# A change to a kernel

A Trainium2 kernel in raw Bass. Each change is traced through the code before it is run; then its result is given, and at the end why.

## The inputs

From the reference program:

~~~python
D_MODEL = 1024
BATCH = 1
SEQ = 1024
DEPTH = 2
DEC_BATCH = 8
DEC_SEQ = 8
PAST_LEN = 2048
PAGE_SIZE = 128
F32 = jnp.float32
N_EVEN = (DEPTH + 1) // 2
N_ODD = DEPTH // 2
GLA_HEADS = 4
GLA_DK = 64
GLA_DV = 128
GLA_GATE_RANK = 16
GLA_TAU = 16.0
GLA_CHUNK = 16
DSA_HEADS = 8
DSA_KV_HEADS = 2
DSA_GROUP = DSA_HEADS // DSA_KV_HEADS
HEAD_DIM = 64
IDX_HEADS = 8
IDX_DIM = 64
DSA_TOPK = 256
DSA_QBLOCK = 128
SWA_HEADS = 16
SWA_KV_HEADS = 4
SWA_GROUP = SWA_HEADS // SWA_KV_HEADS
WINDOW = 128
ROPE_THETA = 150000.0
D_FF = -(-8 * D_MODEL // (3 * 256)) * 256
ALPHA = (2.0 * DEPTH) ** 0.25
BETA = (8.0 * DEPTH) ** -0.25
LN_EPS = 1e-5
RMS_EPS = 1e-6
EVEN_COLS = (GLA_HEADS * GLA_DK, GLA_HEADS * GLA_DK, GLA_HEADS * GLA_DV, GLA_HEADS * GLA_DV, GLA_GATE_RANK,
             DSA_HEADS * HEAD_DIM, DSA_KV_HEADS * HEAD_DIM, DSA_KV_HEADS * HEAD_DIM,
             IDX_HEADS * IDX_DIM, IDX_DIM, IDX_HEADS)
EVEN_MIX = GLA_HEADS * GLA_DV + DSA_HEADS * HEAD_DIM
def setup_inputs(seed: int = 0) -> dict:
    key = jax.random.key(seed)
    ks = iter(jax.random.split(key, 32))
    nrm = lambda shape, scale: jax.random.normal(next(ks), shape, F32) * scale
    n_pages = PAST_LEN // PAGE_SIZE
    n_used = DEC_BATCH * n_pages
    n_pool = n_used + (n_used + 3) // 4
    perm = jax.random.permutation(next(ks), n_pool)
    page_table = perm[:n_used].reshape(DEC_BATCH, n_pages).astype(jnp.int32)
    return {
        "x_prompt": nrm((BATCH, SEQ, D_MODEL), 1.0),
        "x_sample": nrm((DEC_BATCH, DEC_SEQ, D_MODEL), 1.0),
        "cache_k": nrm((N_EVEN, n_pool, PAGE_SIZE, DSA_KV_HEADS, HEAD_DIM), 1.0),
        "cache_v": nrm((N_EVEN, n_pool, PAGE_SIZE, DSA_KV_HEADS, HEAD_DIM), 1.0),
        "cache_idx": nrm((N_EVEN, n_pool, PAGE_SIZE, IDX_DIM), 1.0),
        "state_gla": nrm((N_EVEN, DEC_BATCH, GLA_HEADS, GLA_DK, GLA_DV), 1.0),
        "state_swa_k": nrm((N_ODD, DEC_BATCH, WINDOW, SWA_KV_HEADS, HEAD_DIM), 1.0),
        "state_swa_v": nrm((N_ODD, DEC_BATCH, WINDOW, SWA_KV_HEADS, HEAD_DIM), 1.0),
        "page_table": page_table,
        "w_in_even": nrm((N_EVEN, D_MODEL, sum(EVEN_COLS)), D_MODEL ** -0.5),
        "gla_gate_w2": nrm((N_EVEN, GLA_GATE_RANK, GLA_HEADS * GLA_DK), GLA_GATE_RANK ** -0.5),
        "gla_gate_b": nrm((N_EVEN, GLA_HEADS * GLA_DK), 0.1),
        "gla_norm_g": 1.0 + nrm((N_EVEN, GLA_DV), 0.02),
        "w_out_even": nrm((N_EVEN, EVEN_MIX, D_MODEL), EVEN_MIX ** -0.5 * BETA),
        "w_in_odd": nrm((N_ODD, D_MODEL, sum(ODD_COLS)), D_MODEL ** -0.5),
        "swa_sinks": nrm((N_ODD, SWA_HEADS), 1.0),
        "w_out_odd": nrm((N_ODD, ODD_MIX, D_MODEL), ODD_MIX ** -0.5 * BETA),
        "ffn_w_gu": nrm((DEPTH, D_MODEL, 2 * D_FF), D_MODEL ** -0.5),
        "ffn_w_down": nrm((DEPTH, D_FF, D_MODEL), D_FF ** -0.5 * BETA),
        "ln_g": 1.0 + nrm((DEPTH, 2, D_MODEL), 0.02),
        "ln_b": nrm((DEPTH, 2, D_MODEL), 0.02),
    }
def setup_inputs(seed=0):
    import zlib
    import numpy as np
    out = dict(_drawn_inputs(seed))
    spreads = {}
    factors = {'gla_norm_g': 31.054,
     'swa_sinks': 8.0,
     'cache_k': 4.07,
     'cache_v': 3.288,
     'cache_idx': 3.466}
    for name, (base, spread) in spreads.items():
        noise = np.random.default_rng([zlib.crc32(name.encode()), seed]).standard_normal(out[name].shape)
        drawn = base * np.exp(spread * noise) if base else spread * noise
        out[name] = __import__('jax').numpy.asarray(drawn.astype(out[name].dtype))
    for name, factor in factors.items():
        out[name] = (out[name] * factor).astype(out[name].dtype)
    return out
~~~

## The kernel

This version passes the check below. Parts that the changes do not touch are left out, as marked.

~~~python
from contextlib import ExitStack
import math
import concourse.bass as bass
from concourse import mybir
ALU = mybir.AluOpType
ACT = mybir.ActivationFunctionType
AX_X = mybir.AxisListType.X
F32 = mybir.dt.float32
BF16 = mybir.dt.bfloat16
I32 = mybir.dt.int32
U8 = mybir.dt.uint8
P = 128
# ... lines 13 to 15 left out
NS = DEC_BATCH * DEC_SEQ
# ... lines 17 to 21 left out
GLA_H, DK, DV, TAU = 4, 64, 128, 16.0
HD = 64
W_GQ, W_GK, W_GV, W_GR, W_GG, W_DQ, W_DK, W_DV, W_IQ, W_IK, W_IW, W_END = (
    0, 256, 512, 1024, 1536, 1552, 2064, 2192, 2320, 2832, 2896, 2904)
C_GQ, C_GK, C_GV, C_GR, C_DQ, C_IQ, C_GG, C_DK, C_DV, C_IK, C_IW, C_END = (
# ... lines 27 to 33 left out
def by_group(start):
    return [((g * 2 + kv) * HD, start + (kv * 4 + g) * HD, HD) for g in range(4) for kv in range(2)]
# ... lines 36 to 38 left out
def in_projection(nc, st, x_tile, w, chunks, XT, dest, stores, tag, load_x):
# ... lines 40 to 44 left out
    with ExitStack() as ctx:
# ... lines 46 to 48 left out
        ps = ctx.enter_context(nc.psum_tensor(f"{tag}_ps", [P, 8, 512], F32))
# ... lines 50 to 56 left out
        with nc.Block() as block:
# ... lines 58 to 78 left out
            def _(pe):
                if load_x:
                    for i in range(TILES):
                        r = rows(i)
                        pe.wait_ge(x_in[i % 2], 16 * (i // 2 + 1))
                        for h in range(2):
# ... lines 85 to 87 left out
                            for k in range(4):
                                kk = 4 * h + k
                                last = nc.tensor.transpose(ps[:, j % 8, k * P:k * P + r],
                                                           xbuf[0:r, i % 2, kk * P:(kk + 1) * P], st.ident[0:r, 0:r])
# ... lines 92 to 143 left out
def gla(nc, st, A, C, O, H, Hs):
    NL = 8
    with ExitStack() as ctx:
# ... lines 147 to 164 left out
        ps = ctx.enter_context(nc.psum_tensor("gla_ps", [P, 8, 512], F32))
# ... lines 166 to 192 left out
        with nc.Block() as block:
# ... lines 194 to 214 left out
            def _(pe):
                def front_transposes(i):
# ... lines 217 to 221 left out
                    for p in range(2):
                        nc.tensor.transpose(tr[:, p * P:p * P + r], T[0:r, C_GQ + p * P:C_GQ + (p + 1) * P], st.ident[0:r, 0:r])
                        nc.tensor.transpose(tr[:, (2 + p) * P:(2 + p) * P + r], T[0:r, C_GK + p * P:C_GK + (p + 1) * P], st.ident[0:r, 0:r])
                    nc.tensor.transpose(gg_ps[0:16, 0:r], T[0:r, C_GG:C_GG + 16], st.ident[0:r, 0:r]).then_inc(t_done, 1)
# ... lines 226 to 248 left out
                for i in range(TILES):
# ... lines 250 to 253 left out
                    for p in range(2):
                        last = nc.tensor.transpose(misc[0:r, p * P:(p + 1) * P], kin[:, p, 0:r], st.ident[:, :])
# ... lines 256 to 274 left out
                    for h in range(GLA_H):
# ... lines 276 to 280 left out
                        else:
                            last = nc.tensor.matmul(o_of(h, r), oT[:, h % 2, h // 2, :], st.ident[:, :],
# ... lines 283 to 371 left out
            def _(dve):
# ... lines 373 to 437 left out
                def decay_state(i, state, b):
                    dec = decs[:, i % 2]
                    for h in range(GLA_H):
                        c0 = (h // 2) * 256 + (h % 2) * DV
                        ins = nc.vector.scalar_tensor_tensor(
                            out=state[half(h), h // 2, :], in0=state[half(h), h // 2, :],
                            scalar=dec[half(h), h // 2, b:b + 1], in1=misc[half(h), c0:c0 + DV],
# ... lines 445 to 495 left out
AS = HD ** -0.5
IWS = 512.0 ** -0.5
def dsa_prompt(nc, st, A, C, O, H, Hs, XT):
# ... lines 499 to 527 left out
    with ExitStack() as ctx:
# ... lines 529 to 532 left out
        rel = sb("rel", [P, 4, 512])
# ... lines 534 to 539 left out
        Pb, PT = sb("P", [P, 2, SEQ]), sb("PT", [P, 2, NT, P])
        mx, nm, sm, rs = sb("mx", [P, 2]), sb("nm", [P, 2]), sb("sm", [P, NH]), sb("rs", [P, NH])
        ps = ctx.enter_context(nc.psum_tensor("dsa_ps", [P, 8, 512], F32))
# ... lines 543 to 550 left out
        with nc.Block() as block:
# ... lines 552 to 556 left out
            def _(pe):
                def bank7(u):
# ... lines 559 to 561 left out
                    if u[0] == "iq":
                        for g in range(4):
                            last = nc.tensor.transpose(ps[:, 7, g * P:(g + 1) * P], T[:, C_IQ + g * P:C_IQ + (g + 1) * P], st.ident[:, :])
                    elif u[0] == "keys":
                        nc.tensor.transpose(ps[:, 7, 0:P], T[:, C_DK:C_DK + P], st.ident[:, :])
                        last = nc.tensor.transpose(ps[:, 7, P:2 * P], T[:, C_IK:C_IK + P], st.ident[:, :])
                    elif u[0] == "q":
                        for g in range(4):
                            last = nc.tensor.transpose(ps[:, 7, g * P:(g + 1) * P], T[:, C_DQ + g * P:C_DQ + (g + 1) * P], st.ident[:, :])
# ... lines 571 to 591 left out
                def transpose_probs(i, n):
                    a = i * NH + n
                    pe.wait_ge(e_done, a + 1)
                    for c in range(ptg(i)):
# ... lines 596 to 600 left out
                        for j in range(4 * c, min(4 * c + 4, i + 1)):
                            last = nc.tensor.transpose(ps[:, 4 + gn % 2, (j % 4) * P:(j % 4 + 1) * P],
                                                       Pb[:, a % 2, j * P:(j + 1) * P], st.ident[:, :])
                        last.then_inc(pt_done, 1)
                def values(i, n):
# ... lines 606 to 610 left out
                    for j in range(i + 1):
                        last = nc.tensor.matmul(ps[:, 6, h * HD:(h + 1) * HD], PT[:, a % 2, j, :],
                                                H[:, j, C_DV + kv * HD:C_DV + (kv + 1) * HD],
# ... lines 614 to 618 left out
                for i in range(NT):
# ... lines 620 to 629 left out
                    for k in range(KD):
                        c0 = C_GR + k * P if k < 4 else C_DQ + (k - 4) * P
                        last = nc.tensor.transpose(ps[:, 4 + k // 4, (k % 4) * P:(k % 4 + 1) * P],
                                                   T[:, c0:c0 + P], st.ident[:, :])
# ... lines 634 to 636 left out
            def _(act):
                def bank7(u):
# ... lines 639 to 647 left out
                    else:
# ... lines 649 to 651 left out
                        nc.scalar.activation(rel[:, d % 4, 0:n], ps[:, 7, 0:n], ACT.Relu).then_inc(p7_read, 1)
# ... lines 653 to 679 left out
            def _(dve):
                link = chained(dve, dch)
                dve.wait_ge(cin, 16)
                link(nc.vector.tensor_copy(identb[:, :], st.ident[:, :]))
# ... lines 684 to 686 left out
                def add_dots(u):
# ... lines 688 to 693 left out
                    if h == 0:
                        nc.vector.tensor_scalar(part, rel[:, d % 4, 0:n], iws[:, h:h + 1], None, ALU.mult).then_inc(dots_added, 1)
                    else:
                        dve.wait_ge(dots_added, d)
                        nc.vector.scalar_tensor_tensor(out=part, in0=rel[:, d % 4, 0:n], scalar=iws[:, h:h + 1], in1=part,
# ... lines 699 to 729 left out
                for i in range(NT):
# ... lines 731 to 748 left out
                    for kv in range(2):
                        ins = nc.vector.tensor_tensor(
                            T[:, C_DQ + kv * 256:C_DQ + (kv + 1) * 256].rearrange("p (g d) -> p g d", g=4),
                            ps[:, 6, kv * 256:(kv + 1) * 256].rearrange("p (g d) -> p g d", g=4),
                            rs[:, kv::2].unsqueeze(2).to_broadcast([P, 4, HD]), ALU.mult)
                    ins.then_inc(y_done, 1)
                dve.wait_ge(y_done, NT)
PAGES = 16
PAST = PAGES * P
LK = PAST + DEC_SEQ
CHUNKS = [(0, 512), (512, 512), (1024, 512), (1536, 512), (2048, 8)]
def dsa_sample(nc, st, A, C, O, Hs, XT):
    NB, NP_ = DEC_BATCH, DEC_BATCH // 2
# ... lines 762 to 764 left out
    with ExitStack() as ctx:
        sb = lambda n, s, d=F32: ctx.enter_context(nc.sbuf_tensor(f"smp_{n}", s, d))
        sem = lambda n: st.sem(f"smp_{n}")
        pages = sb("pages", [1, NB * PAGES], I32)
        idxp, ikT = sb("idxp", [P, 2, PAGES, HD]), sb("ikT", [HD, 2, LK])
        iqT, ikn = sb("iqT", [HD, NB, 8, DEC_SEQ]), sb("ikn", [HD, NS])
        rel = sb("rel", [NS, 2, 512])
        iwd = sb("iwd", [NS, NB])
        gat, gw = sb("gat", [NS, NB, NS]), sb("gw", [NS, NB, NS])
        sc, wk, m8 = sb("sc", [NS, LK]), sb("wk", [NS, LK]), sb("m8", [NS, 8])
        bias = sb("bias", [NS, LK], BF16)
        c8 = sb("c8", [NS, 8])
        spf, spb = sb("spf", [NS, NP_, P]), sb("spb", [NS, NP_, P], BF16)
        qz, KnT = sb("qz", [P, NB, 2, 4, DEC_SEQ]), sb("KnT", [P, NS])
        Kp, KT = sb("Kp", [P, 2, PAGES, P]), sb("KT", [P, 2, LK])
        Vp, Vn = sb("Vp", [P, 4, PAGES, P]), sb("Vn", [DEC_SEQ, NB, P])
        Pb, PT = sb("P", [P, LK]), sb("PT", [P, PAGES + 1, P])
        mx, nm, sm, rs = sb("mx", [P, 1]), sb("nm", [P, 1]), sb("sm", [P, 1]), sb("rs", [P, 1])
        yq = sb("yq", [P, NP_, HD])
        ps = ctx.enter_context(nc.psum_tensor("smp_ps", [P, 8, 512], F32))
        flat = ps[:, 0:5, :].rearrange("p b n -> p (b n)")
        cin, pin = sem("const_in"), sem("page_table_in")
        ix_in = [sem("index_pages0"), sem("index_pages1")]
        k_in, v_in = [sem("k_pages0"), sem("k_pages1")], [sem(f"v_pages{k}") for k in range(4)]
        w_out, w_in, vn_in = sem("iw_out"), sem("iw_in"), sem("v_new_in")
        h_t, h_c = sem("heads_transposed"), sem("heads_copied")
        it_done, it_copied = sem("index_transposed"), sem("index_copied")
        dt_done, dt_relu, sum_done = sem("dots"), sem("relu"), sem("summed")
        gw_done, b_done = sem("weights_ready"), sem("bias_ready")
        kt_done, kt_copied = sem("k_transposed"), sem("k_copied")
        s_done, m_done, e_done, pt_done, pt_copied = (sem("scores"), sem("max"), sem("probs"), sem("p_transposed"),
                                                      sem("p_copied"))
        o_done, y_done, y_out, y_in, yt_done, yt_copied = (sem("o"), sem("y"), sem("y_out"), sem("y_in"),
                                                           sem("yT"), sem("yT_copied"))
        dch, ach = sem("dve_step"), sem("act_step")
        zeroed = sem("qz_zeroed")
        def load_pages(eng, b, cache, dst, slot, landed):
            with eng.Fori(0, PAGES) as j:
                page = eng.value_load(pages[0:1, bass.ds(j + b * PAGES, 1)], min_val=0, max_val=n_pool - 1)
                src = cache[bass.ds(page, 1)]
                src = src.rearrange("o p k d -> (o p) (k d)") if len(src.shape) == 4 else src.rearrange("o p d -> (o p) d")
                eng.dma_start(dst[:, slot, bass.ds(j, 1), :].rearrange("p o c -> p (o c)"), src).then_inc(landed, 16)
        with nc.Block() as block:
            @block.sync
            def _(sp):
                sp.dma_start(pages[:, :], A["page_table"].rearrange("(o a) b -> o (a b)", o=1)).then_inc(pin, 16)
                sp.dma_start(scr_w, Hs[0:NS, C_IW:C_IW + 8]).then_inc(w_out, 16)
                for dst, src in ((gat[:, :, :], C["gather"]), (c8[:, :], C["causal8"]), (spf[:, :, :], C["spread"])):
                    sp.dma_start(dst, src).then_inc(cin, 16)
                sp.wait_ge(pin, 16)
                sp.wait_ge(w_out, 16)
                for h in range(8):
                    sp.dma_start(iwd[8 * h:8 * h + 8, :], bass.AP(scr_w.tensor, h, [[8, 8], [64, 8]]),
                                 allow_slow_non_contiguous=True).then_inc(w_in, 16)
                for b in range(NB):
                    sp.dma_start(Vn[:, b, :], Hs[8 * b:8 * b + 8, C_DV:C_DV + P]).then_inc(vn_in, 16)
                for b in range(NB):
                    if b >= 2:
                        sp.wait_ge(it_done, 4 * (b - 1))
                    load_pages(sp, b, A["cache_idx"][0], idxp, b % 2, ix_in[b % 2])
                for b in range(NB):
                    if b >= 2:
                        sp.wait_ge(kt_done, 4 * (b - 1))
                    load_pages(sp, b, A["cache_k"][0], Kp, b % 2, k_in[b % 2])
            @block.gpsimd
            def _(pool):
                pool.wait_ge(pin, 16)
                for b in range(4):
                    load_pages(pool, b, A["cache_v"][0], Vp, b % 4, v_in[b % 4])
                for p in range(NP_):
                    pool.wait_ge(y_done, p + 1)
                    for b2 in range(2):
                        pool.dma_start(bass.AP(scr_y.tensor, (2 * p + b2) * DEC_SEQ * 512, [[HD, 8], [512, DEC_SEQ], [1, HD]]),
                                       yq[64 * b2:64 * b2 + 64, p, :]).then_inc(y_out, 16)
                        if p + 2 < NP_:
                            load_pages(pool, 2 * p + 4 + b2, A["cache_v"][0], Vp, (2 * p + b2) % 4, v_in[(2 * p + b2) % 4])
                pool.wait_ge(y_out, 32 * NP_)
                pool.dma_start(Hs[0:NS, C_DQ:C_DQ + 512], scr_y).then_inc(y_in, 16)
                pool.wait_ge(y_in, 16)
            @block.tensor
            def _(pe):
                I64 = st.ident[0:NS, 0:NS]
                for h in range(8):
                    nc.tensor.transpose(ps[0:HD, 0, h * NS:(h + 1) * NS], Hs[0:NS, C_IQ + h * HD:C_IQ + (h + 1) * HD], I64)
                nc.tensor.transpose(ps[0:HD, 1, 0:NS], Hs[0:NS, C_IK:C_IK + HD], I64)
                nc.tensor.transpose(ps[:, 1, NS:2 * NS], Hs[0:NS, C_DK:C_DK + P], I64)
                for g in range(4):
# ... lines 852 to 884 stand in the diff
                    for q in range(4):
                        g = 4 * b + q
                        if g >= 2:
                            pe.wait_ge(kt_copied, g - 1)
                        for j in range(4):
                            last = nc.tensor.transpose(ps[:, 5 + g % 2, j * P:(j + 1) * P], Kp[:, s, 4 * q + j, :], st.ident[:, :])
                        last.then_inc(kt_done, 1)
                pe.wait_ge(dt_relu, 5 * NB)
                for p in range(NP_):
                    if p >= 1:
                        pe.wait_ge(pt_copied, 5 * p)
                    keys_T(2 * p)
                    keys_T(2 * p + 1)
                    pe.wait_ge(kt_copied, 8 * (p + 1))
                    if p == 0:
                        pe.wait_ge(b_done, 1)
                    else:
                        pe.wait_ge(e_done, p)
                    for c, (c0, n) in enumerate(CHUNKS):
                        nc.tensor.matmul(ps[:, c, 0:n], spb[:, p, :], bias[:, c0:c0 + n], start=True, stop=False)
                        for b2 in range(2):
                            last = nc.tensor.matmul(ps[64 * b2:64 * b2 + 64, c, 0:n],
                                                    qz[:, 2 * p + b2, :, :, :].rearrange("d v g q -> d (v g q)"),
                                                    KT[:, b2, c0:c0 + n], start=False, stop=True)
                    last.then_inc(s_done, 1)
                    pe.wait_ge(e_done, p + 1)
                    for c in range(5):
                        g = 5 * p + c
                        if g >= 2:
                            pe.wait_ge(pt_copied, g - 1)
                        for j in range(4 * c, min(4 * c + 4, PAGES + 1)):
                            n = P if j < PAGES else DEC_SEQ
                            last = nc.tensor.transpose(ps[0:n, 5 + g % 2, (j % 4) * P:(j % 4 + 1) * P],
                                                       Pb[:, j * P:j * P + n], st.ident[:, :])
                        last.then_inc(pt_done, 1)
                    pe.wait_ge(pt_copied, 5 * (p + 1))
                    pe.wait_ge(vn_in, 16 * NB)
                    if p >= 1:
                        pe.wait_ge(y_done, p)
                    for b2 in range(2):
                        vs = (2 * p + b2) % 4
                        pe.wait_ge(v_in[vs], 16 * PAGES * (p // 2 + 1))
                        r = slice(64 * b2, 64 * b2 + 64)
                        for j in range(PAGES):
                            nc.tensor.matmul(ps[r, 7, 0:P], PT[:, j, r], Vp[:, vs, j, :], start=(j == 0), stop=False)
                        last = nc.tensor.matmul(ps[r, 7, 0:P], PT[0:DEC_SEQ, PAGES, r], Vn[:, 2 * p + b2, :], start=False, stop=True)
                    last.then_inc(o_done, 1)
                pe.wait_ge(y_in, 16)
                for k in range(KD):
                    c0 = C_GR + k * P if k < 4 else C_DQ + (k - 4) * P
                    last = nc.tensor.transpose(ps[:, 0, k * NS:(k + 1) * NS], Hs[0:NS, c0:c0 + P], I64)
                last.then_inc(yt_done, 1)
            @block.scalar
            def _(act):
                act.wait_ge(h_t, 1)
                nc.scalar.copy(iqT[:, :, :, :].rearrange("d b h q -> d h b q"),
                               ps[0:HD, 0, :].rearrange("d (h b q) -> d h b q", h=8, b=NB)).then_inc(h_c, 1)
                nc.scalar.copy(ikn[:, :], ps[0:HD, 1, 0:NS]).then_inc(h_c, 1)
                nc.scalar.copy(KnT[:, :], ps[:, 1, NS:2 * NS]).then_inc(h_c, 1)
                act.wait_ge(zeroed, 1)
                for kv in range(2):
                    hf = slice(64 * kv, 64 * kv + 64)
                    nc.scalar.copy(qz[hf, :, kv, :, :].rearrange("d b g q -> d g b q"),
                                   ps[hf, 2, 0:4 * NS].rearrange("d (g b q) -> d g b q", g=4, b=NB)).then_inc(h_c, 1)
                act.wait_ge(h_c, 5)
                for b in range(NB):
                    s = b % 2
                    if b >= 2:
                        act.wait_ge(dt_done, 5 * (b - 1))
                    for q in range(4):
# ... lines 955 to 966 stand in the diff
                        if p >= 1 and b2 == 0:
                            act.wait_ge(s_done, p)
                        for q in range(4):
                            act.wait_ge(kt_done, 4 * b + q + 1)
                            ins = nc.scalar.copy(KT[:, b2, 512 * q:512 * (q + 1)], ps[:, 5 + (4 * b + q) % 2, :])
                            if q == 3:
                                link_kn = nc.scalar.copy(KT[:, b2, PAST:LK], KnT[:, 8 * b:8 * b + 8])
                                link_kn.then_inc(kt_copied, 1)
                            else:
                                ins.then_inc(kt_copied, 1)
                    act.wait_ge(m_done, p + 1)
                    if p >= 1:
                        act.wait_ge(pt_done, 5 * p)
                    nc.scalar.activation(Pb[:, :], flat[:, 0:LK], ACT.Exp, bias=nm[:, 0:1], scale=AS,
                                         accum_out=sm[:, 0:1]).then_inc(e_done, 1)
                act.wait_ge(yt_done, 1)
                nc.scalar.copy(XT[:, :, SEQ:NTOK], ps[:, 0, :].rearrange("p (k t) -> p k t", k=KD)).then_inc(yt_copied, 1)
                act.wait_ge(yt_copied, 1)
            @block.vector
            def _(dve):
                link = chained(dve, dch)
                nc.vector.memset(qz[:, :, :, :, :], 0.0).then_inc(zeroed, 1)
                dve.wait_ge(cin, 48)
                link(nc.vector.tensor_copy(spb[:, :, :], spf[:, :, :]))
                dve.wait_ge(w_in, 128)
# ... lines 992 to 997 stand in the diff
                for k in range(TOPK // 8):
                    src = sc if k == 0 else wk
                    link(nc.vector.max(m8[:, :], src[:, :]))
                    link(nc.vector.match_replace(wk[:, :], m8[:, :], src[:, :], TAKEN))
                nc.vector.tensor_scalar(bias[:, :], wk[:, :], -2e38, NEG, ALU.is_ge, ALU.mult).then_inc(b_done, 1)
                for p in range(NP_):
                    dve.wait_ge(s_done, p + 1)
                    link(nc.vector.reduce_max(mx[:, :], flat[:, 0:LK], AX_X))
                    if p >= 1:
                        dve.wait_ge(e_done, p)
                    nc.vector.tensor_scalar(nm[:, :], mx[:, :], -AS, None, ALU.mult).then_inc(m_done, 1)
                    if p >= 1:
                        dve.wait_ge(o_done, p)
                    for c in range(5):
                        g = 5 * p + c
                        dve.wait_ge(pt_done, g + 1)
                        if c < 4:
                            nc.vector.tensor_copy(PT[:, 4 * c:4 * c + 4, :],
                                                  ps[:, 5 + g % 2, :].rearrange("p (a t) -> p a t", a=4)).then_inc(pt_copied, 1)
                        else:
                            nc.vector.tensor_copy(PT[0:DEC_SEQ, PAGES, :], ps[0:DEC_SEQ, 5 + g % 2, 0:P]).then_inc(pt_copied, 1)
                    dve.wait_ge(e_done, p + 1)
                    link(nc.vector.reciprocal(rs[:, :], sm[:, :]))
                    dve.wait_ge(o_done, p + 1)
                    for b2 in range(2):
                        for kv in range(2):
                            r = slice(64 * b2 + 32 * kv, 64 * b2 + 32 * kv + 32)
                            ins = nc.vector.tensor_scalar(yq[r, p, :], ps[r, 7, kv * HD:(kv + 1) * HD], rs[r, 0:1],
                                                          None, ALU.mult)
                    ins.then_inc(y_done, 1)
class LayerNorm:
    def __init__(self, st, ctx, tag, l, which, X, A):
        nc = st.nc
        self.nc, self.X = nc, X
        self.src = [bcast_rows(A["ln_g"][l, which], D), bcast_rows(A["ln_b"][l, which], D)]
        sb = lambda n, s: ctx.enter_context(nc.sbuf_tensor(f"{tag}_{n}", s, F32))
        self.gb, self.stats, self.mv, self.rstd = (sb("gb", [P, 2, D]), sb("stats", [P, 2, 12]), sb("mv", [P, 2, 2]),
                                                   sb("rstd", [P, 2, 1]))
        self.gb_in, self.var_ready, self.std_ready, self.scaled, self.gained, self.norm_done = (
            st.sem(f"{tag}_{n}") for n in ("gb_in", "var_ready", "std_ready", "scaled", "gained", "norm_done"))
    def load(self, eng):
        for k in range(2):
            eng.dma_start(self.gb[:, k, :], self.src[k]).then_inc(self.gb_in, 16)
    def dve_stats(self, i, link):
        r, v, s = rows(i), self.nc.vector, i % 2
        for h in range(2):
            link(v.bn_stats(self.stats[0:r, s, 6 * h:6 * h + 6], self.X[0:r, i, 512 * h:512 * h + 512]))
        link(v.bn_aggr(self.mv[0:r, s, :], self.stats[0:r, s, :]))
        v.tensor_scalar(self.mv[0:r, s, 1:2], self.mv[0:r, s, 1:2], LN_EPS, None, ALU.add).then_inc(self.var_ready, 1)
    def act(self, act, i):
        r, s = rows(i), i % 2
        act.wait_ge(self.var_ready, i + 1)
        if i >= 2:
            act.wait_ge(self.scaled, i - 1)
        self.nc.scalar.activation(self.rstd[0:r, s, :], self.mv[0:r, s, 1:2], ACT.Sqrt).then_inc(self.std_ready, 1)
    def dve_scale(self, dve, i, link):
        r, s = rows(i), i % 2
        dve.wait_ge(self.std_ready, i + 1)
        link(self.nc.vector.reciprocal(self.rstd[0:r, s, :], self.rstd[0:r, s, :]))
        self.nc.vector.tensor_scalar(self.X[0:r, i, :], self.X[0:r, i, :], self.mv[0:r, s, 0:1], self.rstd[0:r, s, :],
                                     ALU.subtract, ALU.mult).then_inc(self.scaled, 1)
    def pool(self, pool, i):
        r = rows(i)
        if i == 0:
            pool.wait_ge(self.gb_in, 32)
        pool.wait_ge(self.scaled, i + 1)
        self.nc.gpsimd.tensor_tensor(self.X[0:r, i, :], self.X[0:r, i, :], self.gb[0:r, 0, :], ALU.mult).then_inc(self.gained, 1)
        pool.wait_ge(self.gained, i + 1)
        self.nc.gpsimd.tensor_tensor(self.X[0:r, i, :], self.X[0:r, i, :], self.gb[0:r, 1, :], ALU.add).then_inc(self.norm_done, 1)
def out_projection(nc, st, A, w, l, XT, X, x_rows):
    tag = f"out{l}"
    with ExitStack() as ctx:
        sem = lambda n: st.sem(f"{tag}_{n}")
        wbuf = ctx.enter_context(nc.sbuf_tensor(f"{tag}_w", [P, 2, KD, 512], F32))
        ps = ctx.enter_context(nc.psum_tensor(f"{tag}_ps", [P, 8, 512], F32))
        ln = LayerNorm(st, ctx, f"{tag}_ln", l, 0, X, A)
        w_in, x_in = [sem("w_in0"), sem("w_in1")], sem("x_in")
        mm_done, added, t_done, t_copied, dch = sem("mm_done"), sem("added"), sem("transposed"), sem("copied"), sem("dve_step")
        w_v = w.rearrange("(k p) n -> p k n", p=P)
        with nc.Block() as block:
# ... lines 1078 to 1083 left out
            def _(pe):
                def transposes(i):
                    pe.wait_ge(ln.norm_done, i + 1)
                    for h in range(2):
# ... lines 1088 to 1090 left out
                        for k in range(4):
                            kk = 4 * h + k
                            last = nc.tensor.transpose(ps[:, 4 + j % 4, k * P:k * P + r], X[0:r, i, kk * P:(kk + 1) * P],
                                                       st.ident[0:r, 0:r])
# ... lines 1095 to 1159 left out
def ffn_up(nc, st, w, tag, XT, aT):
    w_v = w.rearrange("(k p) n -> p k n", p=P)
    with ExitStack() as ctx:
# ... lines 1163 to 1165 left out
        ps = ctx.enter_context(nc.psum_tensor(f"{tag}_ps", [P, 3, 2, 512], F32))
        w_in = [sem("w_in0"), sem("w_in1")]
        mm_done, silu_done, prod_done = sem("mm_done"), sem("silu_done"), sem("prod_done")
        with nc.Block() as block:
# ... lines 1170 to 1181 left out
            def _(pe):
                def body(it, first):
                    for s in range(2):
                        pe.wait_ge(w_in[s], it * 32 + 32)
                        for t, (t0, n) in enumerate(TOKC):
# ... lines 1187 to 1197 left out
            def _(act):
                def body(it, first):
                    for s in range(2):
                        for t, (t0, n) in enumerate(TOKC):
# ... lines 1202 to 1209 left out
            def _(dve):
                with dve.Fori(0, KF // 2) as it:
                    for s in range(2):
                        for t, (t0, n) in enumerate(TOKC):
# ... lines 1214 to 1217 left out
def ffn_down(nc, st, A, l, tag, aT, XT, X, y_out):
    NCH, KH = D // NF, KF // 2
    w_v = A["ffn_w_down"][l].rearrange("(k p) n -> p k n", p=P)
    with ExitStack() as ctx:
        sem = lambda n: st.sem(f"{tag}_{n}")
        wbuf = ctx.enter_context(nc.sbuf_tensor(f"{tag}_w", [P, KF, NF], F32))
        ps = ctx.enter_context(nc.psum_tensor(f"{tag}_ps", [P, 8, 512], F32))
# ... lines 1225 to 1232 left out
        with nc.Block() as block:
# ... lines 1234 to 1250 left out
            def _(pe):
# ... lines 1252 to 1271 left out
                def transposes(i):
                    pe.wait_ge(ln.norm_done, i + 1)
                    for h in range(2):
# ... lines 1275 to 1277 left out
                        for k in range(4):
                            kk = 4 * h + k
                            last = nc.tensor.transpose(ps[:, 6 + j % 2, k * P:k * P + r], X[0:r, i, kk * P:(kk + 1) * P],
                                                       st.ident[0:r, 0:r])
# ... lines 1282 to 1340 left out
def swa_prompt(nc, st, A, C, O, H, XT):
    units = [(m, v) for m in range(2) for v in range(2)]
    NU = len(units)
    with ExitStack() as ctx:
# ... lines 1345 to 1353 left out
        Pb, PT = sb("P", [P, 2, 4, 2 * P]), sb("PT", [P, 2, 8, P])
        ps = ctx.enter_context(nc.psum_tensor("swa_ps", [P, 8, 512], F32))
# ... lines 1356 to 1361 left out
        with nc.Block() as block:
# ... lines 1363 to 1387 left out
            def _(pe):
                pe.wait_ge(const_ready, 1)
                for i in range(NT):
                    T = H[:, i, :]
                    w, k0 = (P, P) if i == 0 else (2 * P, 0)
                    c0 = max(i - 1, 0) * P
# ... lines 1394 to 1396 left out
                    for j in range(8):
                        nc.tensor.transpose(ps[:, 4 + j // 4, (j % 4) * P:(j % 4 + 1) * P], T[:, SQ + j * P:SQ + (j + 1) * P],
                                            st.ident[:, :])
                    if i >= 1:
                        pe.wait_ge(y_done, i)
                    for m in range(2):
                        last = nc.tensor.transpose(ps[:, 6, m * P:(m + 1) * P], T[:, SK + m * P:SK + (m + 1) * P], st.ident[:, :])
                    last.then_inc(t_done, 1)
                    pe.wait_ge(t_copied, 3 * (i + 1))
                    def scores(u):
# ... lines 1407 to 1410 left out
                        for b in range(2):
# ... lines 1412 to 1415 left out
                            for g2 in range(2):
                                last = nc.tensor.matmul(o2[:, g2 * w:(g2 + 1) * w], qT[hf, 4 * m + 2 * b + g2, :],
                                                        KT[hf, m, c0:c0 + w], start=False, stop=True, skip_group_check=True)
                        last.then_inc(s_done, 1)
                    def attend(u):
# ... lines 1421 to 1427 left out
                        for g in range(4):
                            for b in range(nb):
                                last = nc.tensor.transpose(ps[:, 4 + g // 2, ((g % 2) * nb + b) * P:((g % 2) * nb + b + 1) * P],
                                                           Pb[:, a % 2, g, b * P:(b + 1) * P], st.ident[:, :])
# ... lines 1432 to 1434 left out
                        for g in range(4):
                            h = (2 * m + v) * 4 + g
                            for b in range(nb):
                                last = nc.tensor.matmul(ps[:, 6 + m, (h % 8) * HD:(h % 8 + 1) * HD], PT[:, a % 2, g * nb + b, :],
                                                        H[:, c0 // P + b, SV + (2 * m + v) * HD:SV + (2 * m + v + 1) * HD],
# ... lines 1440 to 1447 left out
                    for k in range(KD):
                        last = nc.tensor.transpose(ps[:, 4 + k // 4, (k % 4) * P:(k % 4 + 1) * P], T[:, k * P:(k + 1) * P],
                                                   st.ident[:, :])
# ... lines 1451 to 1491 left out
            def _(dve):
                link = chained(dve, dch)
                dve.wait_ge(cin, 64)
                link(nc.vector.tensor_copy(identb[:, :], st.ident[:, :]))
# ... lines 1496 to 1506 left out
                for i in range(NT):
# ... lines 1508 to 1546 left out
                    for m in range(2):
                        ins = nc.vector.tensor_tensor(
                            H[:, i, SQ + 512 * m:SQ + 512 * m + 512].rearrange("p (h d) -> p h d", d=HD),
                            ps[:, 6 + m, :].rearrange("p (h d) -> p h d", d=HD),
                            rs[:, 8 * m:8 * m + 8].unsqueeze(2).to_broadcast([P, 8, HD]), ALU.mult)
# ... lines 1552 to 1554 left out
def swa_sample(nc, st, A, C, O, H, XT):
    NB, NK = DEC_BATCH, P + DEC_SEQ
    scr = nc.dram_tensor("scratch_ys", (NS, D), F32, kind="Internal").ap()
    T = H[:, NT, :]
    with ExitStack() as ctx:
# ... lines 1560 to 1567 left out
        Pb, PT = sb("P", [P, NB, NK]), sb("PT", [P, NB, P])
        PTn = sb("PTn", [DEC_SEQ, NB, P])
        yq, Y = sb("yq", [P, NB, HD]), sb("Y", [NS, D])
        ps = ctx.enter_context(nc.psum_tensor("sws_ps", [P, 8, 512], F32))
# ... lines 1572 to 1578 left out
        with nc.Block() as block:
            @block.sync
            def _(sp):
# ... lines 1582 to 1594 left out
                for b in range(NB):
                    sp.dma_start(bass.AP(scr.tensor, b * DEC_SEQ * D, [[HD, 16], [D, DEC_SEQ], [1, HD]]), yq[:, b, :]).then_inc(y_out, 16)
# ... lines 1597 to 1600 left out
            def _(pe):
                I64 = st.ident[0:NS, 0:NS]
# ... lines 1603 to 1608 left out
                for b in range(0, NB, 2):
# ... lines 1610 to 1612 left out
                    for j in range(4):
                        last = nc.tensor.transpose(ps[:, 6 + g % 2, j * P:(j + 1) * P],
                                                   Kb[:, b + j // 2, (j % 2) * P:(j % 2 + 1) * P], st.ident[:, :])
# ... lines 1616 to 1627 left out
                for b in range(NB):
                    nc.tensor.transpose(ps[:, 3 + b // 4, (b % 4) * P:(b % 4 + 1) * P], Pb[:, b, 0:P], st.ident[:, :])
                for b in range(NB):
                    last = nc.tensor.transpose(ps[0:DEC_SEQ, 6 + b // 4, (b % 4) * P:(b % 4 + 1) * P], Pb[:, b, P:NK], st.ident[:, :])
# ... lines 1632 to 1678 left out
            def _(dve):
                link = chained(dve, dch)
                link(nc.vector.memset(qz[:, :, :, :, :, :], 0.0))
                link(nc.vector.tensor_copy(identb[:, :], st.ident[:, :]))
# ... lines 1683 to 1698 left out
                for kv in range(4):
                    r, v = slice(32 * kv, 32 * kv + 32), kv % 2
                    ins = nc.vector.tensor_tensor(
                        yq[r, :, :], ps[r, 0:2, :].rearrange("p c (b d) -> p (c b) d", b=4)[:, :, v * HD:(v + 1) * HD],
                        rs[r, :].unsqueeze(2).to_broadcast([32, NB, HD]), ALU.mult)
# ... lines 1704 to 1738 left out
def build(nc, A, C, O):
    with ExitStack() as ctx:
        st = State(nc, ctx)
        st.ident = st.sbuf("ident", [P, P])
        s_c = st.sem("const_in")
        with nc.Block() as block:
            @block.sync
            def _(sp):
                sp.dma_start(st.ident[:, :], C["ident"]).then_inc(s_c, 16)
# ... lines 1748 to 1753 left out
        with ExitStack() as mix:
            Hs = mix.enter_context(nc.sbuf_tensor("Hs", [P, C_END], F32))
            with ExitStack() as mixp:
                H = mixp.enter_context(nc.sbuf_tensor("H", [P, NT, C_END], F32))
                stores = []
                for out_p, out_s, a, b in ((O[2], O[8], C_DK, C_DV), (O[3], O[9], C_DV, C_IK), (O[4], O[10], C_IK, C_IK + HD)):
# ... lines 1760 to 1799 left out
def shape_constants():
    import numpy as np
    c = {"ident": np.eye(128, dtype=np.float32)}
# ... lines 1803 to 1835 left out
def kernel(**inputs):
# ... lines 1837 to 1850 left out
    for i, shape in enumerate(_OUTS):
# ... lines 1852 to 1855 left out
~~~

## The check

Each version is built for the chip and then run in the instruction-level simulator with its race detector on. The run must end, and the outputs must be finite and agree with the reference within bounds. A version can fail by a data race, a semaphore race, a deadlock, NaN or inf, wrong values, a read of memory that it has not written, or a refusal by the build. The simulator fills memory that was never written with NaN and refuses most reads of bytes that still belong to an earlier tile. The race detector takes semaphore waits and drains, with what follows from them, as order. Queue order serves between TensorE's matmuls and transposes, except in the row-tile case below; on another engine it does not order a compute instruction's write after an earlier compute instruction's read, whatever the distance. It also counts as data races, when nothing orders them, two engines on one PSUM bank and 32-partition quadrant, reads included; two matmuls from different row tiles of one tiling mode into one bank and quadrant; and two Pool instructions in which different Q7 cores both read or both write the same 16 partitions, the cores being counted from each operand's start partition. A wait on an engine's compute instruction covers its earlier compute instructions. Most reads of SBUF or PSUM bytes last written under another tensor's name are refused, padding included.

## Change 1, to the kernel above

~~~diff
--- before.py
+++ after.py
@@ -852,33 +852,38 @@
                     last = nc.tensor.transpose(ps[:, 2, g * NS:(g + 1) * NS], Hs[0:NS, C_DQ + g * P:C_DQ + (g + 1) * P], I64)
                 last.then_inc(h_t, 1)
                 pe.wait_ge(h_c, 5)
+                def index_keys_T(b, q):
+                    s, g = b % 2, 4 * b + q
+                    if q == 0:
+                        pe.wait_ge(ix_in[s], 16 * PAGES * (b // 2 + 1))
+                    if g >= 1:
+                        pe.wait_ge(it_copied, g + (g - 1) // 4)
+                    for j in range(4):
+                        last = nc.tensor.transpose(ps[0:HD, 5, j * P:(j + 1) * P], idxp[:, s, 4 * q + j, :], st.ident[:, :])
+                    last.then_inc(it_done, 1)
+                def add_heads(b, c):
+                    g, n = 5 * b + c, CHUNKS[c][1]
+                    pe.wait_ge(dt_relu, g + 1)
+                    if g == 0:
+                        pe.wait_ge(gw_done, 1)
+                    nc.tensor.matmul(ps[0:NS, c, 0:n], gw[:, b, :], rel[:, g % 2, 0:n],
+                                     start=(b == 0), stop=(b == NB - 1)).then_inc(sum_done, 1)
+                for q in range(4):
+                    index_keys_T(0, q)
                 for b in range(NB):
                     s = b % 2
-                    pe.wait_ge(ix_in[s], 16 * PAGES * (b // 2 + 1))
-                    for q in range(4):
-                        g = 4 * b + q
-                        if g >= 1:
-                            pe.wait_ge(it_copied, g + (g - 1) // 4)
-                        for j in range(4):
-                            last = nc.tensor.transpose(ps[0:HD, 5, j * P:(j + 1) * P], idxp[:, s, 4 * q + j, :], st.ident[:, :])
-                        last.then_inc(it_done, 1)
                     pe.wait_ge(it_copied, 5 * (b + 1))
-                    def add_heads(c):
-                        g, (c0, n) = 5 * b + c, CHUNKS[c]
-                        pe.wait_ge(dt_relu, g + 1)
-                        if g == 0:
-                            pe.wait_ge(gw_done, 1)
-                        nc.tensor.matmul(ps[0:NS, c, 0:n], gw[:, b, :], rel[:, g % 2, 0:n],
-                                         start=(b == 0), stop=(b == NB - 1)).then_inc(sum_done, 1)
                     for c, (c0, n) in enumerate(CHUNKS):
                         g = 5 * b + c
                         if g >= 2:
                             pe.wait_ge(dt_relu, g - 1)
                         nc.tensor.matmul(ps[0:NS, 6 + g % 2, 0:n], iqT[:, b, :, :].rearrange("d h q -> d (h q)"),
                                          ikT[:, s, c0:c0 + n], start=True, stop=True).then_inc(dt_done, 1)
-                        if c >= 1:
-                            add_heads(c - 1)
-                    add_heads(4)
+                        if c < 4 and b + 1 < NB:
+                            index_keys_T(b + 1, c)
+                        if g >= 1:
+                            add_heads((g - 1) // 5, (g - 1) % 5)
+                add_heads(NB - 1, 4)
                 def keys_T(b):
                     s = b % 2
                     pe.wait_ge(k_in[s], 16 * PAGES * (b // 2 + 1))
@@ -955,12 +960,6 @@
                         act.wait_ge(it_done, 4 * b + q + 1)
                         nc.scalar.copy(ikT[:, s, 512 * q:512 * (q + 1)], ps[0:HD, 5, :]).then_inc(it_copied, 1)
                     nc.scalar.copy(ikT[:, s, PAST:LK], ikn[:, 8 * b:8 * b + 8]).then_inc(it_copied, 1)
-                    for c, (c0, n) in enumerate(CHUNKS):
-                        g = 5 * b + c
-                        act.wait_ge(dt_done, g + 1)
-                        if g >= 2:
-                            act.wait_ge(sum_done, g - 1)
-                        nc.scalar.activation(rel[:, g % 2, 0:n], ps[0:NS, 6 + g % 2, 0:n], ACT.Relu).then_inc(dt_relu, 1)
                 for p in range(NP_):
                     for b2 in range(2):
                         b = 2 * p + b2
@@ -992,6 +991,13 @@
                 for b in range(NB):
                     link(nc.vector.tensor_scalar(gw[:, b, :], gat[:, b, :], iwd[:, b:b + 1], IWS, ALU.mult, ALU.mult))
                 dve.sem_inc(gw_done, 1)
+                for b in range(NB):
+                    for c, (c0, n) in enumerate(CHUNKS):
+                        g = 5 * b + c
+                        dve.wait_ge(dt_done, g + 1)
+                        if g >= 2:
+                            dve.wait_ge(sum_done, g - 1)
+                        nc.vector.tensor_scalar(rel[:, g % 2, 0:n], ps[0:NS, 6 + g % 2, 0:n], 0.0, None, ALU.max).then_inc(dt_relu, 1)
                 dve.wait_ge(sum_done, 5 * NB)
                 link(nc.vector.tensor_copy(sc[:, 0:PAST], ps[0:NS, 0:4, :].rearrange("p b n -> p (b n)")))
                 link(nc.vector.tensor_tensor(sc[:, PAST:LK], ps[0:NS, 4, 0:8], c8[:, :], ALU.add))
~~~

### Trace

**Step 1. The hunks, in order.**
- Hunk 1 (PE): the index-key transposes move into `index_keys_T(b, q)`: bank 5, `idxp`, `it_done`, `it_copied`, `ix_in`. The head sums move into `add_heads(b, c)`: banks 0 to 4, `gw`, `rel`, `dt_relu`, `gw_done`, `sum_done`. Batch 0's transposes run before the loop. Batch b+1's run inside batch b's chunk loop at c = 0..3. The sum for dot g-1 follows dot g, and one last `add_heads(NB - 1, 4)` ends it.
- Hunk 2 (ACT): the Relu loop is removed with its waits on `dt_done` and `sum_done` and its increments of `dt_relu`.
- Hunk 3 (DVE): the same loop is added after `gw_done`, as `tensor_scalar(..., 0.0, None, ALU.max)`, reading banks 6 and 7 and writing `rel`.

**Step 2. Index-key transposes against the copies out of bank 5.**
ACT adds five to `it_copied` per batch: four from bank 5 and one for the `PAST:LK` tail. The PE wait is `it_copied, g + (g - 1) // 4`.
- g = 1, 2, 3: values 1, 2, 3, so the preceding copy is done.
- g = 4 (b=1, q=0): 4 + 0 = 4, the q=3 copy of batch 0. The tail copy does not touch bank 5.
- g = 5: 5 + 1 = 6, batch 0's five plus batch 1's first.
- g = 16 (b=4, q=0): 16 + 3 = 19, and three batches give 15, plus four.
- g = 31: 31 + 7 = 38, which is 35 + 3, the q=2 copy of batch 7.

Each transpose group starts only after bank 5 has been emptied. ACT reads group g after `it_done, 4 * b + q + 1`, so ACT and PE never meet in bank 5.

**Step 3. Is `ikT` overwritten early, now that the transposes run ahead?**
ACT writes slot b%2. For b >= 2 it first waits `dt_done, 5 * (b - 1)`. At b=2 this is 5, all five dots of batch 0, the last readers of slot 0. At b=7 it is 30, the dots of batches 0 to 5, the last reader of slot 1 being batch 5. While PE reads batch b's slot, ACT fills the other. PE reads only after `it_copied, 5 * (b + 1)`, which includes the tail. The overwrite is ordered.

**Step 4. The `idxp` slots and `ix_in`.**
`index_keys_T(b, 0)` waits `ix_in[s]` for 256 * (b//2 + 1): b=1 waits 256 on semaphore 1, b=2 waits 512 on semaphore 0. SP issues load b only after `it_done, 4 * (b - 1)`, which for b=2 is 4, all transposes of batch 0. No later load can feed an earlier wait, because the load for b+2 starts only after the transposes of b, which themselves follow that wait. Each threshold is therefore the full count for its loads. Queue order does not guarantee DMA completion, but the full count does. Values q = 1..3 need no new wait, since q=0 precedes them on the PE.

**Step 5. Can the four parties block one another?**
First trip, b=0:
- c=0: dot 0; transposes (1,0) need `it_copied` 4, already 5; no sum.
- c=1: dot 1 (g<2); transposes (1,1) need 6. ACT at b=1 has no `dt_done` wait and has (1,0), so it supplies 6. `add_heads(0,0)` needs `dt_relu` 1 and `gw_done` 1; DVE supplies `gw_done` before its relu loop and `dt_relu` 1 after dot 0.
- c=2: dot 2 needs `dt_relu` 1, already met. `add_heads(0,1)` needs 2, and DVE's g=1 waits only for `dt_done` 2.
- c=3: `add_heads(0,2)` needs 3; DVE's g=2 waits `sum_done` 1, the sum of dot 0, done at c=1.

Middle, b=3, c=1, g=16: transposes (4,1) have g=17 and need `it_copied` 21. ACT at b=4 waits `dt_done` 15, and PE has issued 17 dots. The sum of dot 15 needs `dt_relu` 16, whose DVE trip waits `sum_done` 14; dots 0 to 14 were summed by then.

Last: g=39 has no transposes and sums dot 38. Then `add_heads(7, 4)` waits `dt_relu` 40; DVE's trip 39 needs `dt_done` 40 and `sum_done` 38. Forty sums are counted, as `sum_done, 5 * NB` expects.

Loads: batch b+1's load waits `it_done` 4b, reached before batch b begins. No cycle appears.

**Step 6. DVE's start.**
Does PE depend on DVE before DVE depends on PE? PE waits `h_c` 5; ACT's last two copies need `zeroed`, which DVE raises first. DVE then waits `cin` 48 and `w_in` 128, both SP DMAs issued before any `it_done` wait. DVE reaches the new loop without PE's help.

**Step 7. Banks 6 and 7, and `rel`.**
Dot g writes bank 6 + g%2 after `dt_relu, g - 1`, meaning trip g-2, the last reader of that bank, has finished. DVE reads after `dt_done, g + 1`. While DVE reads one bank, PE writes the other, bank 5, or banks 0 to 4. ACT touches only bank 5 here. `rel[:, g % 2]` is rewritten after `sum_done, g - 1`, the sum that read dot g-2's slot. PE reads `rel` after `dt_relu, g + 1`. The c=4 trips write and read the same 8 columns.

**Step 8. Accumulation.**
Sum banks 0 to 4 each hold one group, `start` at b=0 and `stop` at b=7. Starts in banks 5, 6 and 7 clear only those banks, as the Trainium skill's PSUM page says of the zero region. Banks 0 to 2 held head transposes, read by ACT before `h_c` 5. Dots and sums contract 64 rows from partition 0 while the index-key and key transposes contract 128, but no two of them share a bank unordered.

**Step 9. What did ACT's removed work order by the way?**
`pe.wait_ge(dt_relu, 5 * NB)` formerly covered ACT's earlier reads too. Now it covers DVE directly. The key transposes write banks 5 and 6. Bank 6's last reader is DVE trip 38, covered. Bank 5's last reader is ACT's copy for batch 7, covered by PE's own `it_copied` 40. ACT may now enter the key phase while DVE still does relu, yet its first read waits `kt_done` 1, which follows `dt_relu` 40. `KnT` was closed by ACT's `h_c` 5. DVE's read of banks 0 to 4 is followed by scores only after `b_done`.

**Step 10. Operands and names.**
The input is one PSUM tensor with an immediate scalar, the output fp32 SBUF: legal on VectorE. `max(x, 0)` equals Relu for finite x. `g`, `n`, `s` and `last` are local in the helpers; `s` remains set for the dots.

**Step 11. Weighing.**
No fault stands. The riskiest new access is ACT filling `ikT` for b+1 while PE is still in batch b; `act.wait_ge(dt_done, 5 * (b - 1))` closes it. Next is the handover of bank 5, closed by `it_copied` 40. The forecast is a pass.

Verdict before the run: it passes the check (chance of passing: 94 in 100).

### Result

The version passed the check.

## Why change 1 passed

A near version deadlocked:

~~~text
DeadlockException: Deadlock detected!
simulate(): machine quiescent with 20 timeline(s) still parked — deadlock:
  core 0 I-6461: parked on SemWait { wait: SyncWait { sync_type: semaphore, id: 115, ant_name: Some("smp_index_transposed"), wait_mode: sem_ge_imm, wait_value: Some(8), wait_reg: None }, receive_overhead_ns: 0 }
  core 0 I-7051: parked on SemWait { wait: SyncWait { sync_type: semaphore, id: 130, ant_name: Some("smp_y"), wait_mode: sem_ge_imm, wait_value: Some(1), wait_reg: None }, receive_overhead_ns: 8 }
[cut]
~~~

From that version to this one:

~~~diff
--- before.py
+++ after.py
@@ -992,4 +992,11 @@
                     link(nc.vector.tensor_scalar(gw[:, b, :], gat[:, b, :], iwd[:, b:b + 1], IWS, ALU.mult, ALU.mult))
                 dve.sem_inc(gw_done, 1)
+                for b in range(NB):
+                    for c, (c0, n) in enumerate(CHUNKS):
+                        g = 5 * b + c
+                        dve.wait_ge(dt_done, g + 1)
+                        if g >= 2:
+                            dve.wait_ge(sum_done, g - 1)
+                        nc.vector.tensor_scalar(rel[:, g % 2, 0:n], ps[0:NS, 6 + g % 2, 0:n], 0.0, None, ALU.max).then_inc(dt_relu, 1)
                 dve.wait_ge(sum_done, 5 * NB)
                 link(nc.vector.tensor_copy(sc[:, 0:PAST], ps[0:NS, 0:4, :].rearrange("p b n -> p (b n)")))
~~~

The rule is in the code: a semaphore rises only by its increments. The change removes ACT's Relu loop, the only raiser of `dt_relu`, while PE still waits in `add_heads` on `pe.wait_ge(dt_relu, g + 1)`. The new DVE loop, ending in `.then_inc(dt_relu, 1)`, is what keeps this alive.

The near version lacks that loop. PE issues dots 0 and 1 and the transposes for (0,0) to (0,3), (1,0) and (1,1), so `it_done` reaches 6. It then parks in `add_heads(0, 0)` on `dt_relu` 1. SP's load for b=3 waits `it_done, 4 * (b - 1)`, which is 8; the message shows exactly that wait on `smp_index_transposed`. The wait on `smp_y` for 1 is likely Pool's `pool.wait_ge(y_done, p + 1)` at p=0. PE's own wait is in the cut part, so its place is inferred from the code.

With the loop, trip g needs `dt_done` g+1 and `sum_done` g-1. PE has issued dot g before it asks for the sum of dot g-1, so each side's need is already behind the other. The same waits, with PE's waits on `dt_relu`, order banks 6 and 7 and both `rel` slots. In bank 5, `pe.wait_ge(it_copied, g + (g - 1) // 4)` lets a transpose group in only after the last copy out.

On a chip. No chip run of this version is shown, and a pass in the simulator leaves that open.

The trace in hindsight. The forecast was right. Step 5 decided it: on the first, a middle and the last trips it matched the `dt_relu` value PE asks for with the DVE trip that gives it, and step 6 showed that DVE reaches the new loop without PE. The values hold: `it_copied` 19 at g=16, 21 at g=17 and 38 at g=31; `dt_done` 30 at b=7. The passing run settles, for the simulator, the handover of bank 5, the `ikT` slots and the row-tile doubt in step 8. The near version's message agrees with the code: `it_done` stops, by the code, at 6, below the 8 that the message shows SP waiting for. Step 6 leans on left-out lines: it takes on trust that `chained`, whose body is not printed, makes `link` wait on nothing but DVE's own steps.

To carry over. When a loop that both waits and increments moves to another engine, find who now raises each semaphore it used to raise, and run the first trips to see that every wait of the reordered consumer has its increment already reachable.
